# A change to a kernel

A Trainium2 kernel in raw Bass. Each change is traced through the code before it is run; then its result is given, and at the end why.

## The inputs

From the reference program:

~~~python
D_MODEL = 1024
BATCH = 1
SEQ = 256
DEPTH = 2
DEC_BATCH = 8
DEC_SEQ = 1
PAST_LEN = 2048
PAGE_SIZE = 128
N_EVEN = (DEPTH + 1) // 2
N_ODD = DEPTH // 2
MIX_WIDTH = D_MODEL
GLA_HEADS = 4
GLA_VALUE = MIX_WIDTH // 2
GLA_DV = GLA_VALUE // GLA_HEADS
GLA_DK = GLA_DV // 2
GLA_LOWRANK = 16
GATE_NORMALIZER = 16.0
GLA_CHUNK = 64
CONV_CH = MIX_WIDTH - GLA_VALUE
CONV_K = 3
IN0_WIDTHS = (GLA_HEADS * GLA_DK, GLA_HEADS * GLA_DK, GLA_VALUE, GLA_VALUE, GLA_LOWRANK,
              CONV_CH, CONV_CH, CONV_CH)
IN0_DIM = sum(IN0_WIDTHS)
S5_WIDTH = D_MODEL
S5_GROUP = 16
S5_GROUPS = S5_WIDTH // S5_GROUP
S5_STATE = 64
D_FF = 11 * 256
N_EXPERTS = 8
TOP_K = 2
D_FF_EXPERT = 7 * D_MODEL // 2
EPS = 1e-6
kernel_name = "hybrid_gla_shortconv_s5_moe_decode_step"
~~~

The reference program's inputs, by name, type and shape:

~~~text
x_prompt: float32 [1, 256, 1024]
x_sample: float32 [8, 1, 1024]
c_prompt: float32 [1, 1024]
c_sample: float32 [8, 1024]
state_gla: float32 [8, 1, 4, 64, 128]
state_conv: float32 [8, 1, 2, 512]
state_s5_re: float32 [8, 1, 64, 64]
state_s5_im: float32 [8, 1, 64, 64]
w_ada: float32 [2, 1024, 6144]
b_ada: float32 [2, 6144]
g_norm: float32 [2, 4, 1024]
w_in0: float32 [1, 1024, 3088]
w_gate_up: float32 [1, 16, 256]
b_gate_up: float32 [1, 256]
g_head_norm: float32 [1, 128]
w_conv: float32 [1, 3, 512]
w_out0: float32 [1, 1024, 1024]
w_ffn_gate: float32 [1, 1024, 2816]
w_ffn_up: float32 [1, 1024, 2816]
w_ffn_down: float32 [1, 2816, 1024]
w_in1: float32 [1, 1024, 1024]
s5_a_re: float32 [1, 64, 64]
s5_a_im: float32 [1, 64, 64]
s5_log_dt: float32 [1, 64]
s5_b_re: float32 [1, 64, 64, 16]
s5_b_im: float32 [1, 64, 64, 16]
s5_c_re: float32 [1, 64, 16, 64]
s5_c_im: float32 [1, 64, 16, 64]
s5_d: float32 [1, 64, 16]
w_glu: float32 [1, 1024, 2048]
w_router: float32 [1, 1024, 8]
w_exp_gate: float32 [1, 8, 1024, 3584]
w_exp_up: float32 [1, 8, 1024, 3584]
w_exp_down: float32 [1, 8, 3584, 1024]
~~~

## The kernel

This version passes the check below. Parts that the changes do not touch are left out, as marked.

~~~python
from contextlib import ExitStack
import numpy as np
import concourse.bass as bass
from concourse import mybir
ALU = mybir.AluOpType
ACT = mybir.ActivationFunctionType
AX = mybir.AxisListType
F32 = mybir.dt.float32
F32R = mybir.dt.float32r
I32 = mybir.dt.int32
P = 128
D = 1024
KT = D // P
TP = 256
NS = 8
T = TP + NS
NC = 1 + NS
# ... lines 18 to 21 left out
FF = 2816
FT = FF // P
EXPERTS = 8
FFE = 3584
W = 512
NCHK = FFE // W
S5T = 32
EPS = 1e-6
PIECE = KT * W
RING = 3
HALF = PIECE // 2
# ... lines 33 to 40 left out
N_IN0 = 24
IN0_COLS = [0, 512, 1024, 1552, 2064, 2576]
GLR_COL = 1536
TILES, _n = {}, 0
for _name, _count in (("ada0", 12), ("glr", 1), ("in0", N_IN0), ("ada1a", 4), ("gla", H), ("out0", KT),
# ... lines 46 to 53 stand in the diff
                 s5_d, w_glu, w_router, w_exp_gate, w_exp_up, w_exp_down,
                 y_prompt, y_sample, gla_prompt, conv_prompt, s5_re_prompt, s5_im_prompt,
                 gla_sample, conv_sample, s5_re_sample, s5_im_sample):
    with ExitStack() as ctx:
        ctx.enter_context(nc.allow_non_contiguous_dma(reason="small vectors and states"))
        def sb(name, shape, dt=F32):
            return ctx.enter_context(nc.sbuf_tensor(name, shape, dt))
        def sem(name):
            return ctx.enter_context(nc.semaphore(name))
        ring = [sb(f"ring{i}", [P, PIECE]) for i in range(RING)]
        w_hi = [sb(f"w_hi{i}", [P, HALF], F32R) for i in range(3)]
        w_lo = [sb(f"w_lo{i}", [P, HALF], F32R) for i in range(3)]
        parts = sb("parts", [P, 2 * KT * T], F32R)
        xT = sb("xT", [P, KT, T])
        hT = sb("hT", [P, KT, T])
        fT = sb("fT", [P, KT, T])
# ... lines 70 to 82 left out
        modrow = sb("modrow", [NC, W])
# ... lines 84 to 92 left out
        bank = [ctx.enter_context(nc.psum_tensor(f"bank{i}", [P, W], F32)) for i in range(8)]
        row_bank, ms_bank = bank[5], bank[6]
        def tile_bank(n):
            return bank[0 if TILES["ada1b"] <= n < TILES["glu"] else n % 4]
# ... lines 97 to 102 left out
        def view(at, *shape, rows=P):
            assert at + int(np.prod(shape)) <= ARENA
            return shaped(arena[0:rows, at:at + int(np.prod(shape))], shape)
        sq_flat = sq[:, :, :].rearrange("p a b -> p (a b)")
        fT_flat = fT[:, :, :].rearrange("p a b -> p (a b)")
# ... lines 108 to 111 left out
        xrow = view(0, 3, D)
        crow = view(3072, D, rows=NC)
# ... lines 114 to 117 left out
        v_tok = view(V * T, 2, W)
# ... lines 119 to 121 left out
        attn = view(6600, 2, W)
# ... lines 123 to 135 left out
        vs_tok = hT[0:NS, 0:2, :].rearrange("p a b -> p (a b)")[:, 0:512]
        hid = view(0, FT, T)
        silu_g = view(FT * T, 4, T)
        up_c = view((FT + 4) * T, 4, T)
# ... lines 140 to 143 left out
        c_pad = view(4928, 2, W)
        xri = [view(at, 2, T) for at in (5952, 6480, 12080)]
        c_raw = view(7920, 2, KT * 64)
        bb = view(8944, 2, W)
        b_raw = view(9968, 2, W)
        s_in = view(9968, 2, NS, S5T)
        s_out = view(9968 + W, 2, NS, S5T)
# ... lines 151 to 159 left out
        zg_sig = view(5952, 4, T)
        out_rows = view(11568, 2, P, rows=S5T)
        s_out_rows = view(11824, 4, P)
        x_tok = view(0, 3, D)
        def two(at, *shape):
            n = int(np.prod(shape))
            return [shaped(parts[:, at + n * i:at + n * i + n], shape) for i in range(2)]
        xg = two(0, KT, P)
        g_act = view(4096, 2, W)
        h_act = view(5120, 2, W)
        h_t = [two(2048 + 2 * W * i, W) for i in range(2)]
        y_job = view(7168, 2, W)
# ... lines 172 to 175 left out
        before = view(9352, P)
# ... lines 177 to 189 left out
        earlier = view(10344, EXPERTS, EXPERTS)
# ... lines 191 to 194 left out
        over_e = view(10472, EXPERTS)
        lot_base = view(10480, 16)
        lot_expert = view(10496, 16)
        over_tmp = view(10512, 16)
        over_base = view(10528, 1)
# ... lines 200 to 205 stand in the diff
            sem(n) for n in ("consts_ready", "v_step", "p_step", "a_step", "t_step"))
        start_t, start_copied, cs_ready = (sem(n) for n in ("start_t", "start_copied", "cs_ready"))
        acc_full, acc_free, row_t, mod_ready = (sem(n) for n in ("acc_full", "acc_free", "row_t", "mod_ready"))
        sq_ready, ms_ready, inv_ready, rstd_ready, h_ready, x_ready = (
            sem(n) for n in ("sq_ready", "ms_ready", "inv_ready", "rstd_ready", "h_ready", "x_ready"))
        z_full, z_copied, gate_parts, b_ready, exps_ready, kd_ready, qk_ready = (
            sem(n) for n in ("z_full", "z_copied", "gate_parts", "b_ready", "exps_ready", "kd_ready", "qk_ready"))
        tok_full, tok_copied, att_full, att_masked, ds_full, s_ready = (
            sem(n) for n in ("tok_full", "tok_copied", "att_full", "att_masked", "ds_full", "s_ready"))
        spread_ready, kv_full, kv_added, mixed_o, mixed_y, conv_u = (
            sem(n) for n in ("spread_ready", "kv_full", "kv_added", "mixed_o", "mixed_y", "conv_u"))
        osq_ready, oms_ready, oinv_ready, orstd_ready = (
            sem(n) for n in ("osq_ready", "oms_ready", "oinv_ready", "orstd_ready"))
        s5_loaded, c_raw_loaded, s5_rows_ready, exp_ready, trig_ready, s5_cols_t, s5_cols = (
            sem(n) for n in ("s5_loaded", "c_raw_loaded", "s5_rows_ready", "exp_ready", "trig_ready", "s5_cols_t",
                             "s5_cols"))
        bb_ready, pads_ready, tr_full, tr_copied = (sem(n) for n in ("bb_ready", "pads_ready", "tr_full", "tr_copied"))
        whole_turns, turn_ready, table_ready, bu_full, bu_used, w_ready, z_ready, xre_ready, xim_ready, y_full, y_used = (
            sem(n) for n in ("whole_turns", "turn_ready", "table_ready", "bu_full", "bu_used", "w_ready", "z_ready",
                             "xre_ready", "xim_ready", "y_full", "y_used"))
        last_copied, gelu_ready, s5_t, s5_out, glu_ready, s5_stored = (
            sem(n) for n in ("last_copied", "gelu_ready", "s5_t", "s5_out", "glu_ready", "s5_stored"))
        logits_full, logits_copied, lg_full, xt_full, xt_copied, moe_consts, lg_ready, sel_ready, pos_full, jobs_ready = (
            sem(n) for n in ("logits_full", "logits_copied", "lg_full", "xt_full", "xt_copied", "moe_consts",
                             "lg_ready", "sel_ready", "pos_full", "jobs_ready"))
        first_half_used, hi_ready, lo_ready = (sem(n) for n in ("first_half_used", "hi_ready", "lo_ready"))
        gath_full, xg_hi_ready, xg_lo_ready, gate_full, up_full, g_ready, h_act_ready, ht_full, ht_hi_ready, ht_lo_ready, down_done = (
            sem(n) for n in ("gath_full", "xg_hi_ready", "xg_lo_ready", "gate_full", "up_full", "g_ready", "h_act_ready",
                             "ht_full", "ht_hi_ready", "ht_lo_ready", "down_done"))
        y_ready, pick_ready, pickw_ready, spread_full, spread_copied, back_full, back_added = (
            sem(n) for n in ("y_ready", "pick_ready", "pickw_ready", "spread_full", "spread_copied",
                             "back_full", "back_added"))
        outs_t, outs_copied, y_stored = sem("outs_t"), sem("outs_copied"), sem("y_stored")
        hid_ready, out_done = sem("hid_ready"), sem("out_done")
        def columns(w, c0, n=W):
            return w[:, c0:c0 + n].rearrange("(k p) n -> p k n", p=P), KT, n
        pieces = [columns(w_ada[0], W * i) for i in range(12)]
        pieces += [columns(w_in0[0], c) for c in IN0_COLS]
        pieces += [columns(w_ada[1], W * i) for i in range(4)]
        pieces += [columns(w_out0[0], W * i) for i in range(2)]
        for i in range(0, FF, W):
            n = min(W, FF - i)
            pieces += [columns(w_ffn_gate[0], i, n), columns(w_ffn_up[0], i, n)]
        for i in range(4):
            for half in range(2):
                rows = w_ffn_down[0][half * FF // 2:(half + 1) * FF // 2, 256 * i:256 * i + 256]
                pieces.append((rows.rearrange("(k p) n -> p k n", p=P), FT // 2, 256))
        pieces += [columns(w_in1[0], W * i) for i in range(2)]
        pieces += [columns(w_ada[1], W * i) for i in range(4, 12)]
        for i in range(2):
# ... lines 256 to 264 stand in the diff
            return ring[i % RING][:, 0:k * n].rearrange("p (k n) -> p k n", n=n)
        NPIECES = len(pieces)
        DENSE_HALVES = 0
        kinds = [("gate", 0), ("up", 0)]
        for c in range(1, NCHK):
            kinds += [("gate", c), ("up", c), ("down", c - 1)]
# ... lines 271 to 281 stand in the diff
            return NH * j + DENSE_HALVES + h + 1
        def half_free(eng, j, h):
            kind, c = kinds[h // 2]
            if h % 2 == 0:
                eng.wait_ge(first_half_used, EXPERT_PIECES * j + h // 2 + 1)
# ... lines 287 to 300 stand in the diff
            with eng.Fori(0, EXPERTS) as j:
                body(j)
            eng.wait_ge(jobs_ready, 2)
            more = eng.value_load(tabi[0:1, 0:1], min_val=0, max_val=OVER)
            with eng.If(more > 0):
                with eng.Fori(0, more) as k:
                    body(k + EXPERTS)
            return more + EXPERTS
        block = ctx.enter_context(nc.Block())
        @block.sync
        def _(sp):
            for i, (src, k, n) in enumerate(pieces):
# ... lines 313 to 356 stand in the diff
                else:
                    sp.dma_start(y_sample[:, 0, :], x_tok[0:NS, b, :]).then_inc(y_stored, 16)
            sp.wait_ge(y_stored, 48)
        @block.gpsimd
        def _(pool):
# ... lines 362 to 370 left out
            pool.memset(mean_d[:, :], 1.0 / D)
# ... lines 372 to 396 left out
            pool.wait_ge(acc_free, TILES["in0"] + N_IN0)
            u = pT[:, CH_C:CH_C + 4, :]
            tmp = pT[:, CH_H:CH_H + 4, :]
            y = hT[:, 4:8, :]
# ... lines 401 to 428 left out
            for i, src in enumerate((s5_a_re, s5_a_im)):
                pool.dma_start(s5_rows[:, i, :], src[0].rearrange("(t g) p -> t (g p)", g=2)).then_inc(s5_loaded, 16)
            pool.dma_start(log_dt[:, 0:2], s5_log_dt[0].rearrange("(t g) -> t g", g=2)).then_inc(s5_loaded, 16)
            for i, src in enumerate((s5_b_re, s5_b_im)):
                pool.dma_start(b_raw[:, i, :].rearrange("q (t i) -> q t i", i=16),
                               src[0].rearrange("(t g) p i -> (g p) t i", g=2)).then_inc(s5_loaded, 16)
            for i, src in enumerate((state_s5_re, state_s5_im)):
                pool.dma_start(s_rows[:, i, :].rearrange("q (h n) -> q h n", h=2),
                               src.rearrange("(h s) n (t g) p -> (s n t) h (g p)", h=2, g=2)).then_inc(s5_loaded, 16)
# ... lines 438 to 440 left out
            for i, src in enumerate((s5_c_re, s5_c_im)):
                pool.dma_start(c_raw[:, i, :].rearrange("q (k p) -> q k p", p=64),
                               src[0].rearrange("(k g) i p -> (g i) k p", g=8)).then_inc(c_raw_loaded, 16)
            pool.wait_ge(c_raw_loaded, 32)
            pool.wait_ge(bb_ready, 1)
            pool.wait_ge(acc_full, TILES["down"] + KT)
# ... lines 447 to 459 left out
            def rotate_re(j):
# ... lines 461 to 464 left out
                pool.tensor_tensor(x[:, 0, 0:TP], x[:, 0, 0:TP], wk[:, 1, :], ALU.subtract).then_inc(xre_ready, 1)
            pads(0)
            for j in range(S5T + 1):
                if j < S5T:
# ... lines 469 to 471 left out
                    pool.tensor_tensor(wk[:, 2, :], wk[:, 2, :], wk[:, 3, :], ALU.subtract).then_inc(w_ready, 1)
# ... lines 473 to 482 left out
            pool.wait_ge(glu_ready, KT)
# ... lines 484 to 504 left out
        def _(act):
# ... lines 506 to 515 left out
            for at, src in ((0, g_norm.rearrange("l j (t p) -> (l j t) p", p=P)),
# ... lines 517 to 520 left out
                act.dma_start(rawB[at:at + src.shape[0], :], src).then_inc(vec_loaded, 16)
# ... lines 522 to 524 left out
            def evac(out, func=ACT.Copy, rows=P, n=T, **more):
                act.wait_ge(acc_full, tile[0] + 1)
                act.activation(out, tile_bank(tile[0])[0:rows, 0:n], func, **more).then_inc(acc_free, 1)
                tile[0] += 1
            def ada(i):
                if i:
                    act.wait_ge(row_t, i)
                evac(modrow[:, :], rows=NC, n=W)
            def norm(src):
                act.activation(sq[:, :, :], src[:, :, :], ACT.Square).then_inc(sq_ready, 1)
# ... lines 535 to 539 left out
            def last_states(j):
                act.wait_ge(xre_ready, j + 1)
                act.wait_ge(xim_ready, j + 1)
                act.activation(s_last[:, :, j], xri[j % 3][:, :, TP - 1], ACT.Copy)
                act.activation(s_out[:, :, :, j], xri[j % 3][:, :, TP:T], ACT.Copy).then_inc(last_copied, 1)
            act.wait_ge(start_t, 1)
            act.activation(csT[:, :, :].rearrange("p k c -> p (k c)"), bank[4][:, 0:KT * NC], ACT.Silu)\
# ... lines 547 to 551 left out
            evac(pT[0:LOWRANK, GLR, :], rows=LOWRANK)
            for t in range(N_IN0):
                if t < K_:
                    evac(pT[:, t, :], scale=0.125)
                elif OG <= t < CH_H:
                    evac(pT[:, t, :], ACT.Silu)
                else:
                    evac(pT[:, t, :])
# ... lines 560 to 574 left out
            for h in range(H):
                evac(oT[:, h, :])
            act.wait_ge(acc_free, TILES["gla"] + H)
# ... lines 578 to 580 left out
            act.wait_ge(kv_added, 2 * H)
            act.wait_ge(out_done, 16 * 12)
            for t in range(KT):
                evac(fT[:, t, :])
            act.wait_ge(acc_free, TILES["out0"] + KT)
# ... lines 586 to 597 stand in the diff
                    act.activation(R("mag"), R("dr"), ACT.Exp).then_inc(exp_ready, 1)
                    act.wait_ge(s5_rows_ready, 2)
                    act.activation(R("sin"), R("turns"), ACT.Sin, scale=TWO_PI)
                    step(act.activation(R("cos"), R("turns"), ACT.Abs))
                    act.activation(R("cos"), R("cos"), ACT.Sin, scale=-TWO_PI, bias=half_pi[0:S5T, :])\
                        .then_inc(trig_ready, 1)
            for t in range(KT):
                evac(fT[:, t, :])
            act.wait_ge(acc_free, TILES["down"] + KT)
            norm(fT)
            act.wait_ge(x_ready, 3)
            norm(xT)
            for t in range(KT):
                evac(uT[:, t, :])
            def copies(k):
                for n in range(3):
# ... lines 614 to 618 left out
                    act.activation(out, bank[7][:, 0:out.shape[1]], ACT.Copy).then_inc(tr_copied, 1)
# ... lines 620 to 657 left out
            act.activation(hT[:, :, :], hT[:, :, :], ACT.Gelu_apprx_tanh).then_inc(gelu_ready, 1)
            for i in range(2):
                act.wait_ge(s5_t, i + 1)
                if i == 0:
                    act.activation(out_rows.rearrange("q a b -> q (a b)"), bank[1][0:S5T, 0:256], ACT.Copy)\
                        .then_inc(s5_out, 1)
# ... lines 664 to 674 stand in the diff
            norm(xT)
            act.wait_ge(logits_full, 1)
            act.activation(logits_t, bank[7][0:EXPERTS, 0:T], ACT.Copy).then_inc(logits_copied, 1)
            for n in range(6):
                rows = P if n < 4 else NS
                act.wait_ge(xt_full, n + 1)
                if n >= 4:
                    act.wait_ge(moe_consts, 1)
                act.activation(x_tok[0:rows, n // 2, W * (n % 2):W * (n % 2) + W], bank[n % 4][0:rows, :], ACT.Copy)\
# ... lines 684 to 686 left out
            def xg_hi(j):
                for half in range(2):
                    act.wait_ge(gath_full, 2 * j + half + 1)
                    act.activation(xg[0][:, 4 * half:4 * half + 4, :].rearrange("q a b -> q (a b)"),
                                   bank[7 if half == 0 else 2][:, :], ACT.Copy).then_inc(xg_hi_ready, 1)
# ... lines 692 to 694 left out
            def job(j):
                def ht_hi(c):
                    act.wait_ge(ht_full, NCHK * j + c + 1)
                    act.activation(h_t[c % 2][0], bank[6][:, :], ACT.Copy).then_inc(ht_hi_ready, 1)
                for m, (kind, c) in enumerate(kinds):
                    for h in (2 * m, 2 * m + 1):
                        half_free(act, j, h)
                        split_hi(act, *half_after(j, h))
                    if kind == "gate":
                        if c >= 2:
                            act.wait_ge(h_act_ready, NCHK * j + c - 1)
                        act.activation(g_act[:, c % 2, :], bank[2 * (c % 2)][:, :], ACT.Silu).then_inc(g_ready, 1)
# ... lines 707 to 714 stand in the diff
            njobs = for_jobs(act, job)
            act.wait_ge(back_added, KT * njobs + KT)
            norm(fT)
        @block.vector
        def _(dve):
# ... lines 720 to 732 left out
            def coefs(l, part, which):
                g = [bview(vecB[:, (4 * l + 2 * part + j) * KT:(4 * l + 2 * part + j + 1) * KT], [P, KT, NC], 2)
                     for j in range(2)]
                at = 24 * part
                if which == "pre":
                    step(dve.scalar_tensor_tensor(out=coefA[2 * l + part][:, :, :], in0=modT[l][:, at + 8:at + 16, :],
                                                  scalar=1.0, in1=g[0], op0=ALU.add, op1=ALU.mult))
                else:
                    step(dve.tensor_tensor(coefG[2 * l + part][:, :, :], modT[l][:, at + 16:at + 24, :], g[1],
# ... lines 742 to 748 left out
            def pre(l, part):
# ... lines 750 to 752 left out
                for k in range(KT):
                    dve.tensor_scalar(hT[:, k, 0:TP], sq[:, k, 0:TP], A[:, k, 0:1], B[:, k, 0:1], ALU.mult, ALU.add)
                step(dve.tensor_tensor(hT[:, :, TP:T], sq[:, :, TP:T], A[:, :, 1:NC], ALU.mult))
                dve.tensor_tensor(hT[:, :, TP:T], hT[:, :, TP:T], B[:, :, 1:NC], ALU.add).then_inc(h_ready, 1)
            def post(l, part):
                inverse()
                G = coefG[2 * l + part]
                step(dve.tensor_tensor(sq[:, :, :], fT[:, :, :], bview(rstd[:, :], [P, KT, T], 1), ALU.mult))
# ... lines 761 to 783 left out
            step(dve.scalar_tensor_tensor(out=z_gate, in0=e_pos, scalar=0.0, in1=e_neg, op0=ALU.min, op1=ALU.subtract))
# ... lines 785 to 789 left out
            for a in range(2):
                b4 = b_cum[:, a, 0:TP].rearrange("p (c t) -> p c t", t=CH)
                ins = dve.tensor_tensor(e_dec[:, a, :].rearrange("p (c t) -> p c t", t=CH),
                                        b4[:, :, CH - 1:CH].broadcast_to([P, NCH, CH]), b4, ALU.subtract)
# ... lines 794 to 814 left out
            for c in range(NCH):
                src = bank[(4, 6, 7, 4)[c]]
# ... lines 817 to 819 left out
                for h in range(H):
                    rows, a = slice(64 * (h % 2), 64 * (h % 2) + 64), h // 2
                    new, add = s_chunk[rows, c, a, :], src[rows, P * h:P * h + P]
# ... lines 823 to 849 left out
            for h in range(H):
                src = bank[5][:, 128:128 + T] if h == 3 else bank[(6, 7, 4)[h]][:, 0:T]
                ins = dve.tensor_scalar(head_rstd[:, h, :], src, 1.0 / P, EPS, ALU.mult, ALU.add)
# ... lines 853 to 856 left out
            dve.scalar_tensor_tensor(out=hT[:, 0:H, :], in0=oT, scalar=vecB[:, 78:79], in1=pT[:, OG:OG + 4, :],
# ... lines 858 to 863 left out
            def prepare(part):
                V = dve
                if part == 0:
# ... lines 867 to 872 left out
                    step(V.tensor_scalar(R("tmp"), R("th"), MAGIC, MAGIC, ALU.add, ALU.subtract))
                    step(V.tensor_tensor(R("turns"), R("th"), R("tmp"), ALU.subtract))
                    step(V.tensor_scalar(R("hi"), R("turns"), 3072.0, 3072.0, ALU.add, ALU.subtract))
                    V.tensor_tensor(R("lo"), R("turns"), R("hi"), ALU.subtract).then_inc(s5_rows_ready, 1)
# ... lines 877 to 880 left out
                else:
# ... lines 882 to 888 left out
                    step(V.tensor_tensor(R("fre"), R("fre"), R("tmp"), ALU.add))
                    V.tensor_tensor(R("fim"), R("abim"), R("are"), ALU.mult)
                    step(V.tensor_tensor(R("tmp"), R("cos"), R("aim"), ALU.mult))
                    step(V.tensor_tensor(R("fim"), R("fim"), R("tmp"), ALU.subtract))
# ... lines 893 to 899 stand in the diff
                if t == 12:
                    prepare(1)
            dve.wait_ge(s5_cols_t, 1)
            dve.tensor_copy(cols.rearrange("q a b -> q (a b)"), bank[7][:, 0:256]).then_inc(s5_cols, 1)
# ... lines 904 to 911 left out
            dve.tensor_tensor(new[0], new[0], raw[1], ALU.subtract)
# ... lines 913 to 921 left out
            dve.tensor_tensor(s_in[:, 0, :, :], s_in[:, 0, :, :], s_out[:, 0, :, :], ALU.subtract)
# ... lines 923 to 929 left out
            def rest(j):
                dve.wait_ge(whole_turns, j + 1)
                t = turn[j % 2]
                step(dve.scalar_tensor_tensor(out=t, in0=steps_t, scalar=cols[:, 6, j:j + 1], in1=t,
                                              op0=ALU.mult, op1=ALU.subtract))
# ... lines 935 to 963 left out
            def s5_y(k):
                dve.wait_ge(y_full, 4 * k + 4)
                dve.scalar_tensor_tensor(out=hT[:, k, :], in0=uT[:, k, :], scalar=vecB[:, 79 + k:80 + k],
# ... lines 967 to 983 left out
            mod_rows(22)
            mod_rows(23)
            dve.wait_ge(mod_ready, 24)
            coefs(1, 0, "post")
# ... lines 988 to 994 stand in the diff
            pre(1, 1)
            dve.memset(fT[:, :, :], 0.0)
            dve.wait_ge(moe_consts, 1)
            dve.wait_ge(lg_full, 1)
# ... lines 999 to 1005 left out
            dve.tensor_tensor(ex, lg, bview(m_tok, [P, 3, EXPERTS], 2), ALU.subtract).then_inc(lg_ready, 1)
# ... lines 1007 to 1024 left out
            def picks(j):
                for b in range(3):
                    ins = dve.tensor_scalar(pick[:, b, :], slots, job_slot[:, b, bass.ds(j, 1)], None, ALU.is_equal)
# ... lines 1028 to 1036 left out
            step(dve.tensor_tensor(over_at, over_pos, over_f, ALU.subtract))
            for k in range(OVER):
# ... lines 1039 to 1048 left out
                step(dve.tensor_scalar(job_slot[:, :, EXPERTS + k], m_tok, over_base, None, ALU.subtract))
# ... lines 1050 to 1053 left out
            def xg_lo(j):
                for half in range(2):
                    dve.wait_ge(xg_hi_ready, 2 * j + half + 1)
                    hi, lo = (xg[i][:, 4 * half:4 * half + 4, :].rearrange("q a b -> q (a b)") for i in range(2))
                    dve.tensor_tensor(lo, bank[7 if half == 0 else 2][:, :], hi.bitcast(F32), ALU.subtract)\
                        .then_inc(xg_lo_ready, 1)
# ... lines 1060 to 1062 left out
            def back(j):
                for k in range(KT):
                    dve.wait_ge(back_full, KT * j + k + 1)
                    dve.tensor_tensor(fT[:, k, :], fT[:, k, :], bank[7 - k % 2][:, 0:T], ALU.add).then_inc(back_added, 1)
            def job(j):
                def ht_lo(c):
                    dve.wait_ge(ht_hi_ready, NCHK * j + c + 1)
                    dve.tensor_tensor(h_t[c % 2][1], bank[6][:, :], h_t[c % 2][0].bitcast(F32), ALU.subtract)\
                        .then_inc(ht_lo_ready, 1)
                for m, (kind, c) in enumerate(kinds):
# ... lines 1073 to 1075 left out
                    if (kind, c) == ("gate", 0):
                        back(j)
                    if kind == "gate" and c:
                        ht_lo(c - 1)
                    if kind == "up":
                        dve.wait_ge(g_ready, NCHK * j + c + 1)
                        if c >= 2:
                            dve.wait_ge(ht_full, NCHK * j + c - 1)
                        dve.tensor_tensor(h_act[:, c % 2, :], g_act[:, c % 2, :], bank[2 * (c % 2) + 1][:, :],
                                          ALU.mult).then_inc(h_act_ready, 1)
                    if (kind, c) == ("up", 1):
                        for b in range(3):
                            ins = dve.tensor_scalar(pick_w[:, b, :], slots, job_slot[:, b, bass.ds(j, 1)],
                                                    job_w[:, b, bass.ds(j, 1)], ALU.is_equal, ALU.mult)
                        ins.then_inc(pickw_ready, 1)
                    if (kind, c) == ("down", 2):
                        dve.wait_ge(spread_full, j + 1)
                        dve.tensor_copy(spread, bank[7][:, 0:T]).then_inc(spread_copied, 1)
# ... lines 1094 to 1101 stand in the diff
            for n in range(6):
                rows = P if n < 4 else NS
                dve.wait_ge(outs_t, n + 1)
                dve.tensor_copy(x_tok[0:rows, n // 2, W * (n % 2):W * (n % 2) + W], bank[n % 4][0:rows, :])\
                    .then_inc(outs_copied, 1)
        @block.tensor
        def _(pe):
# ... lines 1109 to 1118 left out
            def next_tile():
                n = tile[0]
                if TILES["ada1b"] <= n <= TILES["glu"]:
                    pe.wait_ge(acc_free, n)
                elif n >= 4:
                    pe.wait_ge(acc_free, n - 3)
                tile[0] += 1
                return tile_bank(n)
            def next_piece():
                i = piece[0]
                pe.wait_ge(ring_loaded[i % RING], 16 * (i // RING + 1))
                piece[0] += 1
                return slot(i)
            def product(out, w, c, src, kts, first, last):
                for j, k in enumerate(kts):
                    ins = mm(out, w[:, j, c:c + P], src[:, k, :], first and j == 0, last and j == len(kts) - 1)
                return ins
            def ada_part(w, out, ks):
                for k in ks:
                    ins = mm(out[0:NC, :], csT[:, k, :], w[:, k, :], k == 0, k == KT - 1)
                if k == KT - 1:
                    ins.then_inc(acc_full, 1)
            def ada(i):
                ada_part(next_piece(), next_tile(), range(KT))
            def ada_rows(i):
                l_tile = (TILES["ada0"] + i) if i < 12 else (TILES["ada1a"] + i - 12 if i < 16 else TILES["ada1b"] + i - 16)
                pe.wait_ge(acc_free, l_tile + 1)
                if i:
                    pe.wait_ge(mod_ready, i)
                for q in range(4):
                    at = 36 * (i % 2) + NC * q
                    ins = pe.transpose(row_bank[:, at:at + NC], modrow[:, P * q:P * q + P], ident[0:NC, 0:NC])
# ... lines 1151 to 1157 left out
            def dense(tiles, src, n_k=KT):
                for t in range(tiles):
                    if t % 4 == 0:
                        w = next_piece()
                    ins = product(next_tile()[:, 0:T], w, P * (t % 4), src, range(n_k), True, True)
                    ins.then_inc(acc_full, 1)
# ... lines 1164 to 1195 left out
            out = next_tile()
            for k in range(KT):
                ins = mm(out[0:LOWRANK, 0:T], glr_w[:, k, :], hT[:, k, :], k == 0, k == KT - 1)
            ins.then_inc(acc_full, 1)
            dense(N_IN0, hT)
# ... lines 1201 to 1220 left out
            for b in range(2):
                for a in range(2):
                    at = TP * b + P * a
                    ins = pe.transpose(bank[7][:, at:at + P], e_dec[:, a, P * b:P * b + P], ident[:, :])
# ... lines 1225 to 1259 left out
            for h in range(H):
                out = next_tile()
# ... lines 1262 to 1270 left out
                ins.then_inc(acc_full, 1)
# ... lines 1272 to 1274 left out
                ins = mm(out, ones[:, :], sq_flat[:, T * h:T * h + T], True, True)
            ins.then_inc(oms_ready, 1)
            pe.wait_ge(mixed_o, 1)
            pe.wait_ge(mixed_y, 1)
            dense(KT, hT)
# ... lines 1280 to 1292 stand in the diff
                                           ident[0:S5T, 0:S5T])
                    ins.then_inc(s5_cols_t, 1)
                    for i in range(2):
                        for h in range(2):
                            at = 256 * i + P * h
                            ins = pe.transpose(bank[4][:, at:at + P], s_rows[:, i, P * h:P * h + P], ident[:, :])
                    ins.then_inc(s5_cols_t, 1)
            for i in range(4):
                outs = [next_tile()[:, 0:T] for _ in range(2)]
                for half in range(2):
                    w = next_piece()
                    kts = range(half * FT // 2, (half + 1) * FT // 2)
                    if i == 0:
                        pe.wait_ge(hid_ready, kts[-1] + 1)
                    for j, out in enumerate(outs):
                        ins = product(out, w, P * j, hid, kts, half == 0, half == 1)
                        if half == 1:
                            ins.then_inc(acc_full, 1)
# ... lines 1311 to 1313 left out
            dense(KT, hT)
            def tr(k):
                pe.wait_ge(pads_ready, k + 1)
                for n in range(3):
                    if k or n:
                        pe.wait_ge(tr_copied, 3 * k + n)
                    src = bb_pad.rearrange("q a b -> q (a b)") if n == 0 else c_pad[:, n - 1, :]
                    for i in range(2 if n == 0 else 4):
                        ins = pe.transpose(bank[7][:, P * i:P * i + P], src[:, P * i:P * i + P], ident[:, :])
# ... lines 1323 to 1345 left out
            pe.wait_ge(acc_free, TILES["in1"] + KT)
            tr(0)
            bu(0)
            for j in range(S5T + 2):
# ... lines 1350 to 1355 left out
                if j < S5T:
                    if j % 4 == 0:
                        ada_w, ada_out = next_piece(), next_tile()
# ... lines 1359 to 1367 left out
            flat = s_out.rearrange("q i s t -> q i (s t)")
            for i in range(2):
                for h in range(2):
                    ins = pe.transpose(bank[2][:, 256 * i + P * h:256 * i + P * h + P], flat[:, i, P * h:P * h + P],
                                       ident[:, :])
# ... lines 1373 to 1383 stand in the diff
            for k in range(KT):
                ins = mm(bank[7][0:EXPERTS, 0:T], router_w[:, k, :], hT[:, k, :], k == 0, k == KT - 1)
            ins.then_inc(logits_full, 1)
            def token_rows(src, n, full):
                b, cols_ = n // 2, slice(P * (n // 2), min(P * (n // 2) + P, T))
                rows = cols_.stop - cols_.start
                for q in range(4):
                    ins = pe.transpose(bank[n % 4][0:rows, P * q:P * q + P], src[:, 4 * (n % 2) + q, cols_], ident[:, :])
                ins.then_inc(full, 1)
            for n in range(4):
                token_rows(hT, n, xt_full)
# ... lines 1395 to 1400 left out
            for n in range(4, 6):
                pe.wait_ge(xt_copied, n - 3)
                token_rows(hT, n, xt_full)
# ... lines 1404 to 1428 left out
            def job(j):
                def hidden(kind, c, full):
                    out = bank[2 * (c % 2) + (kind == "up")]
                    for h in range(2):
                        n = 2 * kinds.index((kind, c)) + h
                        w = [x[half_slot(n)][:, :].rearrange("p (k n) -> p k n", n=W) for x in (w_hi, w_lo)]
                        pe.wait_ge(lo_ready, half_count(j, n))
# ... lines 1436 to 1440 left out
                def turn_h(c):
                    pe.wait_ge(h_act_ready, NCHK * j + c + 1)
                    if c:
                        pe.wait_ge(ht_lo_ready, NCHK * j + c)
                    for q in range(4):
                        ins = pe.transpose(bank[6][:, P * q:P * q + P], h_act[:, c % 2, P * q:P * q + P], ident[:, :])
                    ins.then_inc(ht_full, 1)
                def down(c):
                    pe.wait_ge(ht_lo_ready, NCHK * j + c + 1)
                    for h in range(2):
                        n = 2 * kinds.index(("down", c)) + h
                        w = [x[half_slot(n)][:, :].rearrange("p (k n) -> p k n", n=D) for x in (w_hi, w_lo)]
                        pe.wait_ge(lo_ready, half_count(j, n))
                        for k in range(2):
                            q = 2 * h + k
                            for a, b in ((0, 0), (1, 0), (0, 1)):
                                for half in range(2):
                                    ins = mm(bank[4 + half][:, :], h_t[c % 2][a][:, P * q:P * q + P],
                                             w[b][:, k, W * half:W * half + W], c == q == a == b == 0,
                                             c == NCHK - 1 and q == 3 and b == 1)
                        ins.then_inc(down_done if h else first_half_used, 1)
                pe.wait_ge(xg_lo_ready, 2 * j + 2)
                hidden("gate", 0, gate_full)
                back(j)
                hidden("up", 0, up_full)
                for c in range(1, NCHK):
                    if c >= 2:
                        pe.wait_ge(h_act_ready, NCHK * j + c - 1)
                    hidden("gate", c, gate_full)
                    if c == 1:
                        pe.wait_ge(back_added, KT * j + KT)
                    turn_h(c - 1)
                    hidden("up", c, up_full)
                    down(c - 1)
                    if c == 3:
                        pe.wait_ge(pickw_ready, j + 1)
                        for b in range(3):
                            rows = P if b < 2 else NS
# ... lines 1479 to 1492 stand in the diff
            pe.wait_ge(x_ready, 5)
            for n in range(6):
                if n >= 4:
                    pe.wait_ge(outs_copied, n - 3)
                token_rows(xT, n, outs_t)
_INS = ["x_prompt", "x_sample", "c_prompt", "c_sample", "state_gla", "state_conv", "state_s5_re", "state_s5_im",
        "w_ada", "b_ada", "g_norm", "w_in0", "w_gate_up", "b_gate_up", "g_head_norm", "w_conv", "w_out0",
        "w_ffn_gate", "w_ffn_up", "w_ffn_down", "w_in1", "s5_a_re", "s5_a_im", "s5_log_dt", "s5_b_re", "s5_b_im",
        "s5_c_re", "s5_c_im", "s5_d", "w_glu", "w_router", "w_exp_gate", "w_exp_up", "w_exp_down"]
_OUTS = [((1, TP, D), "float32"), ((NS, 1, D), "float32"), ((1, 1, 4, 64, 128), "float32"),
# ... lines 1503 to 1505 left out
def kernel(**inputs):
# ... lines 1507 to 1512 left out
    for name in _INS:
        a = _np.ascontiguousarray(inputs[name])
        arrays[f"in_{name}_dram"] = a
        args.append(nc.dram_tensor(f"in_{name}_dram", a.shape, _mybir.dt.from_np(a.dtype), kind="ExternalInput").ap())
    for i, (shape, dtype) in enumerate(_OUTS):
        dt = _mybir.dt.from_np(_np.dtype(dtype))
        args.append(nc.dram_tensor(f"out_{i}_dram", shape, dt, kind="ExternalOutput").ap())
# ... lines 1520 to 1522 left out
~~~

## The check

Each version is built for the chip and then run in the instruction-level simulator with its race detector on. The run must end, and the outputs must be finite and agree with the reference within bounds. A version can fail by a data race, a semaphore race, a deadlock, NaN or inf, wrong values, a read of memory that it has not written, or a refusal by the build. The simulator fills memory that was never written with NaN and refuses most reads of bytes that still belong to an earlier tile. The race detector takes semaphore waits and drains, with what follows from them, as order. Queue order serves between TensorE's matmuls and transposes, except in the row-tile case below; on another engine it does not order a compute instruction's write after an earlier compute instruction's read, whatever the distance. It also counts as data races, when nothing orders them, two engines on one PSUM bank and 32-partition quadrant, reads included; two matmuls from different row tiles of one tiling mode into one bank and quadrant; and two Pool instructions in which different Q7 cores both read or both write the same 16 partitions, the cores being counted from each operand's start partition. A wait on an engine's compute instruction covers its earlier compute instructions. Most reads of SBUF or PSUM bytes last written under another tensor's name are refused, padding included.

## Change 1, to the kernel above

~~~diff
--- before.py
+++ after.py
@@ -46,8 +46,10 @@
                       ("ffn", 2 * FT), ("down", KT), ("in1", KT), ("ada1b", 8), ("glu", 2 * KT)):
     TILES[_name] = _n
     _n += _count
+GROUPS = [range(i, min(i + 4, FT)) for i in range(0, FT, 4)]
 ROWS = ["are", "aim", "dr", "th", "turns", "hi", "lo", "mag", "sin", "cos", "abre", "abim", "den", "fre", "fim", "tmp"]
 EXPERT_PIECES = 3 * NCHK
+HALVES = 7
 def hybrid_trunk(nc, x_prompt, x_sample, c_prompt, c_sample, state_gla, state_conv, state_s5_re, state_s5_im,
                  w_ada, b_ada, g_norm, w_in0, w_gate_up, b_gate_up, g_head_norm, w_conv, w_out0, w_ffn_gate,
                  w_ffn_up, w_ffn_down, w_in1, s5_a_re, s5_a_im, s5_log_dt, s5_b_re, s5_b_im, s5_c_re, s5_c_im,
@@ -200,6 +202,7 @@
         tabf = view(10532, 8)
         tmp24 = view(10544, 3, EXPERTS)
         ring_loaded = [sem(f"ring_loaded{i}") for i in range(RING)]
+        half_loaded = [sem(f"half_loaded{i}") for i in range(HALVES)]
         c_loaded, vec_loaded, x_loaded, small_loaded, s0_loaded = (
             sem(n) for n in ("c_loaded", "vec_loaded", "x_loaded", "small_loaded", "s0_loaded"))
         consts_ready, v_step, p_step, a_step, t_step = (
@@ -256,9 +259,9 @@
             pieces += [columns(w_glu[0], W * i), columns(w_glu[0], D + W * i)]
         used = [TILES["ada0"] + i + 1 for i in range(12)] + [TILES["in0"] + 4 * i + 4 for i in range(6)]
         used += [TILES["ada1a"] + i + 1 for i in range(4)] + [TILES["out0"] + 4 * i + 4 for i in range(2)]
-        used += [TILES["ffn"] + min(8 * (i // 2) + 8, 2 * FT) for i in range(12)]
+        used += [TILES["ffn"] + min(8 * (i // 2) + (4, 8)[i % 2], (42, 44)[i % 2]) for i in range(12)]
         used += [TILES["down"] + 2 * (i // 2) + 2 for i in range(8)] + [TILES["in1"] + 4 * i + 4 for i in range(2)]
-        used += [TILES["ada1b"] + i + 1 for i in range(8)] + [TILES["glu"] + 8 * (i // 2) + 8 for i in range(4)]
+        used += [TILES["ada1b"] + i + 1 for i in range(8)] + [TILES["glu"] + 4 * i + 4 for i in range(4)]
         assert len(used) == len(pieces)
         def slot(i):
             _, k, n = pieces[i]
@@ -271,11 +274,10 @@
         kinds.append(("down", NCHK - 1))
         released = {"gate": gate_full, "up": up_full, "down": down_done}
         NH = 2 * EXPERT_PIECES
-        def expert_slot(m):
-            n = D if kinds[m][0] == "down" else W
-            return ring[(NPIECES + m) % RING][:, :].rearrange("p (k n) -> p k n", n=n)
-        def expert_count(j, m):
-            return 16 * (EXPERT_PIECES // RING) * j + 16 * ((NPIECES + m) // RING + 1)
+        half_ring = [ring[(NPIECES + i // 2) % RING][:, HALF * (i % 2):HALF * (i % 2) + HALF] for i in range(2 * RING)]
+        half_ring.append(hT[:, :, :].rearrange("p a b -> p (a b)")[:, 0:HALF])
+        def loaded_count(j, h):
+            return 16 * (NH // HALVES) * j + 16 * (h // HALVES + 1)
         def half_slot(h):
             return (DENSE_HALVES + h) % 3
         def half_count(j, h):
@@ -287,14 +289,12 @@
             else:
                 eng.wait_ge(released[kind], NCHK * j + c + 1)
         def split_hi(act, j, h):
-            act.wait_ge(ring_loaded[(NPIECES + h // 2) % RING], expert_count(j, h // 2))
-            src = ring[(NPIECES + h // 2) % RING][:, HALF * (h % 2):HALF * (h % 2) + HALF]
-            act.activation(w_hi[half_slot(h)][:, :], src, ACT.Copy).then_inc(hi_ready, 1)
+            act.wait_ge(half_loaded[h % HALVES], loaded_count(j, h))
+            act.activation(w_hi[half_slot(h)][:, :], half_ring[h % HALVES], ACT.Copy).then_inc(hi_ready, 1)
         def split_lo(dve, j, h):
             dve.wait_ge(hi_ready, half_count(j, h))
-            src = ring[(NPIECES + h // 2) % RING][:, HALF * (h % 2):HALF * (h % 2) + HALF]
-            dve.tensor_tensor(w_lo[half_slot(h)][:, :], src, w_hi[half_slot(h)][:, :].bitcast(F32), ALU.subtract)\
-                .then_inc(lo_ready, 1)
+            dve.tensor_tensor(w_lo[half_slot(h)][:, :], half_ring[h % HALVES], w_hi[half_slot(h)][:, :].bitcast(F32),
+                              ALU.subtract).then_inc(lo_ready, 1)
         def half_after(j, h):
             return (j, h + 3) if h + 3 < NH else (j + 1, h + 3 - NH)
         def for_jobs(eng, body):
@@ -313,44 +313,51 @@
                 if i >= RING:
                     sp.wait_ge(acc_full, used[i - RING])
                 sp.dma_start(slot(i), src).then_inc(ring_loaded[i % RING], 16)
-            def load(j, m, e, first=False):
+            def load(j, h, e, first=False):
                 if not first:
-                    sp.wait_ge(lo_ready, half_count(j, 2 * (m - RING) + 1))
+                    sp.wait_ge(lo_ready, half_count(j, h - HALVES))
+                elif h < 2 * RING:
+                    sp.wait_ge(acc_full, used[NPIECES - RING + h // 2])
                 else:
-                    sp.wait_ge(acc_full, used[NPIECES - RING + m])
-                kind, c = kinds[m]
+                    sp.wait_ge(xt_full, 6)
+                kind, c = kinds[h // 2]
                 if kind == "down":
-                    rows = w_exp_down[0].rearrange("e f n -> (e f) n")[bass.ds(e * FFE + W * c, W), :]
+                    at = W * c + W // 2 * (h % 2)
+                    rows = w_exp_down[0].rearrange("e f n -> (e f) n")[bass.ds(e * FFE + at, W // 2), :]
                     src = rows.rearrange("(k p) n -> p k n", p=P)
                 else:
                     w = w_exp_gate if kind == "gate" else w_exp_up
-                    src = w[0][bass.ds(e, 1), :, W * c:W * c + W].rearrange("e (k p) n -> p (e k) n", p=P)
-                sp.dma_start(expert_slot(m), src).then_inc(ring_loaded[(NPIECES + m) % RING], 16)
+                    at = D // 2 * (h % 2)
+                    rows = w[0].rearrange("e f n -> (e f) n")[bass.ds(e * D + at, D // 2), W * c:W * c + W]
+                    src = rows.rearrange("(k p) n -> p k n", p=P)
+                to = half_ring[h % HALVES].rearrange("p (k n) -> p k n", n=D if kind == "down" else W)
+                sp.dma_start(to, src).then_inc(half_loaded[h % HALVES], 16)
             def job(j, e, after):
-                for m in range(RING, EXPERT_PIECES):
-                    load(j, m, e)
-                for m in range(RING):
-                    load(j + 1, m, after)
+                for h in range(HALVES, NH):
+                    load(j, h, e)
+                for h in range(HALVES):
+                    load(j + 1, h, after)
             def expert_of(n):
                 return sp.value_load(tabi[0:1, bass.ds(n + 1, 1)], min_val=0, max_val=EXPERTS - 1)
-            for m in range(RING):
-                load(0, m, 0, first=True)
+            for h in range(HALVES):
+                load(0, h, 0, first=True)
             with sp.Fori(0, EXPERTS - 1) as j:
                 job(j, j, j + 1)
             sp.wait_ge(jobs_ready, 2)
             more = sp.value_load(tabi[0:1, 0:1], min_val=0, max_val=OVER)
-            for m in range(RING, EXPERT_PIECES):
-                load(EXPERTS - 1, m, EXPERTS - 1)
+            for h in range(HALVES, NH):
+                load(EXPERTS - 1, h, EXPERTS - 1)
             after = expert_of(0)
-            for m in range(RING):
-                load(EXPERTS, m, after)
+            for h in range(HALVES):
+                load(EXPERTS, h, after)
             with sp.If(more > 0):
                 with sp.Fori(0, more) as k:
                     job(k + EXPERTS, expert_of(k), expert_of(k + 1))
             njobs = more + EXPERTS
-            ends = [sp.snap(expert_count(njobs, m)) for m in range(RING)]
+            end = sp.snap(loaded_count(njobs, 0))
             for b in range(3):
-                sp.wait_ge(ring_loaded[(NPIECES + b) % RING], ends[b])
+                for h in range(3 * b, min(3 * b + 3, HALVES)):
+                    sp.wait_ge(half_loaded[h], end)
                 sp.wait_ge(outs_copied, 2 * b + 2)
                 if b < 2:
                     sp.dma_start(y_prompt[0, P * b:P * b + P, :], x_tok[:, b, :]).then_inc(y_stored, 16)
@@ -586,12 +593,14 @@
             norm(fT)
             act.wait_ge(x_ready, 2)
             norm(xT)
-            for t in range(FT):
-                if t >= 4:
-                    act.wait_ge(hid_ready, t - 3)
-                evac(silu_g[:, t % 4, :], ACT.Silu)
-                evac(up_c[:, t % 4, :])
-                if t == 8:
+            for group in GROUPS:
+                for t in group:
+                    if t >= 4:
+                        act.wait_ge(hid_ready, t - 3)
+                    evac(silu_g[:, t % 4, :], ACT.Silu)
+                for t in group:
+                    evac(up_c[:, t % 4, :])
+                if 8 in group:
                     act.wait_ge(s5_loaded, 16 * 7)
                     act.activation(log_dt[:, 2:4], log_dt[:, 0:2], ACT.Exp).then_inc(exp_ready, 1)
                     act.wait_ge(s5_rows_ready, 1)
@@ -664,11 +673,13 @@
                 else:
                     act.activation(s_out_rows.rearrange("q a b -> q (a b)"), bank[2][:, :], ACT.Copy)\
                         .then_inc(s5_out, 1)
-            for t in range(KT):
-                evac(fT[:, t, :])
-                if t >= 4:
-                    act.wait_ge(glu_ready, t - 3)
-                evac(zg_sig[:, t % 4, :], ACT.Sigmoid)
+            for group in (range(0, 4), range(4, 8)):
+                for t in group:
+                    evac(fT[:, t, :])
+                for t in group:
+                    if t >= 4:
+                        act.wait_ge(glu_ready, t - 3)
+                    evac(zg_sig[:, t % 4, :], ACT.Sigmoid)
             act.wait_ge(glu_ready, KT)
             norm(fT)
             act.wait_ge(x_ready, 4)
@@ -707,8 +718,8 @@
                         if c:
                             ht_hi(c - 1)
                     if (kind, c) == ("down", NCHK - 2):
+                        ht_hi(NCHK - 1)
                         xg_hi(j + 1)
-                        ht_hi(NCHK - 1)
                 for half in range(2):
                     ins = act.activation(y_job[:, half, :], bank[4 + half][:, :], ACT.Copy)
                 ins.then_inc(y_ready, 1)
@@ -893,7 +904,8 @@
                     V.tensor_tensor(R("fre"), R("fre"), R("den"), ALU.mult)
                     V.tensor_tensor(R("fim"), R("fim"), R("den"), ALU.mult).then_inc(s5_rows_ready, 1)
             for t in range(FT):
-                dve.wait_ge(acc_free, TILES["ffn"] + 2 * t + 2)
+                group = GROUPS[t // 4]
+                dve.wait_ge(acc_free, TILES["ffn"] + group[0] + len(group) + t + 1)
                 dve.tensor_tensor(hid[:, t, :], silu_g[:, t % 4, :], up_c[:, t % 4, :], ALU.mult).then_inc(hid_ready, 1)
                 if t == 8:
                     prepare(0)
@@ -988,7 +1000,7 @@
             coefs(1, 1, "pre")
             coefs(1, 1, "post")
             for t in range(KT):
-                dve.wait_ge(acc_free, TILES["glu"] + 2 * t + 2)
+                dve.wait_ge(acc_free, TILES["glu"] + 4 * (t // 4) + 4 + t + 1)
                 dve.tensor_tensor(fT[:, t, :], fT[:, t, :], zg_sig[:, t % 4, :], ALU.mult).then_inc(glu_ready, 1)
             post(1, 0)
             dve.wait_ge(x_ready, 4)
@@ -1094,8 +1106,8 @@
                     if (kind, c) == ("down", 3):
                         picks(j + 1)
                     if (kind, c) == ("down", NCHK - 2):
+                        ht_lo(NCHK - 1)
                         xg_lo(j + 1)
-                        ht_lo(NCHK - 1)
             njobs = for_jobs(dve, job)
             back(njobs)
             post(1, 1)
@@ -1280,13 +1292,12 @@
             mean_square()
             mean_square()
             pe.wait_ge(h_ready, 2)
-            for t in range(FT):
-                if t % 4 == 0:
-                    w_gate, w_up = next_piece(), next_piece()
-                product(next_tile()[:, 0:T], w_gate, P * (t % 4), hT, range(KT), True, True).then_inc(acc_full, 1)
-                ins = product(next_tile()[:, 0:T], w_up, P * (t % 4), hT, range(KT), True, True)
-                ins.then_inc(acc_full, 1)
-                if t == 16:
+            for group in GROUPS:
+                for _ in ("gate", "up"):
+                    w = next_piece()
+                    for t in group:
+                        product(next_tile()[:, 0:T], w, P * (t % 4), hT, range(KT), True, True).then_inc(acc_full, 1)
+                if 16 in group:
                     pe.wait_ge(s5_rows_ready, 3)
                     for i, name in enumerate(("mag", "abre", "abim", "fre", "fim", "turns", "hi", "lo")):
                         ins = pe.transpose(bank[7][:, S5T * i:S5T * i + S5T], s5_rows[:, ROWS.index(name), :],
@@ -1373,11 +1384,7 @@
             ins.then_inc(s5_t, 1)
             pe.wait_ge(gelu_ready, 1)
             pe.wait_ge(s5_out, 2)
-            for t in range(KT):
-                if t % 4 == 0:
-                    w_a, w_g = next_piece(), next_piece()
-                for w in (w_a, w_g):
-                    product(next_tile()[:, 0:T], w, P * (t % 4), hT, range(KT), True, True).then_inc(acc_full, 1)
+            dense(2 * KT, hT)
             mean_square()
             mean_square()
             pe.wait_ge(h_ready, 4)
@@ -1479,14 +1486,15 @@
                             ins = pe.transpose(bank[7][:, P * b:P * b + rows], pick_w[0:rows, b, :],
                                                ident[0:rows, 0:rows])
                         ins.then_inc(spread_full, 1)
+                turn_h(NCHK - 1)
                 pe.wait_ge(spread_copied, j + 1)
                 gather(j + 1)
-                turn_h(NCHK - 1)
                 down(NCHK - 1)
             pe.wait_ge(xt_copied, 6)
             pe.wait_ge(jobs_ready, 2)
             gather(0)
             njobs = for_jobs(pe, job)
+            pe.wait_ge(xg_lo_ready, 2 * njobs + 2)
             back(njobs)
             pe.wait_ge(back_added, KT * njobs + KT)
             mean_square()
~~~

### Trace

1. The hunks in order.
 - `GROUPS` (22 tiles as 4,4,4,4,4,2) and `HALVES = 7`.
 - Seven semaphores `half_loaded`.
 - `used` for the ffn and glu pieces.
 - `half_ring` (six ring halves plus 2048 columns of `hT`) and `loaded_count`.
 - `split_hi` and `split_lo` read `half_ring`.
 - SP loads halves, 42 a job, and ends on seven waits.
 - ACT evacuates the ffn by groups (`silu_g`, `up_c`) and the glu by groups (`fT`, `zg_sig`).
 - ACT swaps `ht_hi(NCHK - 1)` and `xg_hi(j + 1)`.
 - DVE gets new `acc_free` counts for `hid` and glu, and the `ht_lo`/`xg_lo` swap.
 - PE runs the ffn by groups, the glu by `dense(2 * KT, hT)`, `turn_h(6)` ahead of `gather(j+1)`, and one new wait before `back(njobs)`.

2. Piece numbers. 12+6+4+2+12+8+2+8+4 gives NPIECES = 58. Ffn pieces alternate gate, up. `used` for i=0..11 gives 4, 8, 12, ..., 40, then min(44,42)=42 and min(48,44)=44. PE runs gates 0..3 on piece 0 (count 4), ups on piece 1 (count 8). The last group has two gates (tiles 40, 41, count 42) and two ups (count 44). Its 256-column pieces are sliced at 0 and 128. Each count is the last reader of its piece. Glu: `dense` takes a piece every four tiles, so counts 4, 8, 12, 16 match `4 * i + 4`.

3. Ffn evacuation. Does DVE's count name the right tile? Group g starts at ffn tile 8g, and up t is tile 8g + len + (t-4g), so the count is 4g + len + t + 1. That is the printed formula: t=0 gives 5, t=11 gives 24, t=21 gives 20+2+22=44. Does `up_c` get overwritten early? For group 4..7 the silu loop has waited for `hid_ready` 1..4 before any up is evacuated, so products 0..3 have read both slots. The last group waits for 17 and 18, enough for slots 0 and 1. Closed.

4. Can the grouped order deadlock around the S5 preparation? ACT now issues the `log_dt` Exp after the evacuations of 8..11. Silu 11 needs `hid_ready` 8, products 0..7. DVE reaches `prepare(0)` only after product 8, so those are done. The ups 8..11 need only PE, whose tiles wait for `acc_free` n-3. ACT then meets `s5_rows_ready` 1 and 2 from `prepare(0)`, while DVE waits only for ACT steps that follow no later product. Silu 12 wants `hid_ready` 9, already given. `prepare(1)` follows product 12, whose inputs come out of group 3; silu 15 wants 12, products 0..11. PE waits `s5_rows_ready` 3 after tile group 16..19, with nothing in that chain needing the last group. Its transposes go to banks 7 and 4, away from banks 0..3. The opening waits of `prepare` are left out; the printed increments form no cycle.

5. Glu evacuation. Sigmoid tile t of group g is glu + 8g + 4 + (t-4g), count 4g + 4 + t + 1, as printed: t=0 gives 5, t=7 gives 16. Sigmoid 4 waits `glu_ready` 1, so slot 0 of `zg_sig` was read. `fT[4..7]` are written before their own products. `next_tile` order and the bank 0 to bank 1 transition are unchanged, tile 121 waiting for `acc_free` 121. Banks 1 and 2 were released by `s5_out` 2.

6. Half slots. 58 % 3 = 1, so halves 0,1 are in ring[1], 2,3 in ring[2], 4,5 in ring[0], 6 in `hT`. The last dense pieces 55, 56, 57 lie in rings 1, 2, 0, and the first loads wait `used[55 + h // 2]`, the right pieces. `hT` has 8*264 = 2112 columns, 2048 used. A half is 4x512 or 2x1024 elements. A gate half starts at row e*1024 + 512*(h%2), and a down half at e*3584 + 512c + 256*(h%2). These equal the halves of the old whole pieces, and the largest row ends at 8192 for e=7.

7. Counts of `half_loaded`. 42/7 = 6 loads per slot per job. Half 0 waits 16, half 20 (slot 6) 48, half 41 (slot 6) 96, half 0 of job 1 112: all consistent. Refill: load(j,7) waits `lo_ready` 42j+1, the split of half 0; load(j+1,0) waits 42(j+1)-6 = 42j+36, half 35, slot 0; load(j+1,6) waits 42(j+1), half 41, slot 6. `lo_ready` follows `hi_ready`, so both readers are done, and each slot has one DMA in flight. The Trainium skill's DMA page asks for one semaphore per in-flight slot and the full 16; both hold. At the end every slot has 96*njobs + 16, which is `loaded_count(njobs, 0)` for all seven.

8. Is `hT` still live when half 6 lands? SP waits `xt_full` 6, set by the last transpose out of `hT`; PE's earlier router products are covered. DVE's writes in `pre(1, 1)` precede `h_ready`, which those PE reads need. Later printed code reads `xT`, `fT`, `sq`, `x_tok`; `post` writes through `sq`. `vs_tok` is a GLA-phase view. Arena views 8192 to 9352 leave 1160 columns and are not `hT`. Hidden lines might read `hT`, but no printed line does. The bytes keep the name `hT`, so no foreign-name read arises. No deadlock either: `xt_full` 6 needs no expert half.

9. Swap at a job's end. PE order is now down(5), turn_h(6), gather(j+1), down(6). turn_h(6) waits `h_act_ready` 7j+7 and `ht_lo_ready` 7j+6, so bank 6 was read. ACT `ht_hi(6)` waits `ht_full`, which is after down(4), so `h_t[0]` is free. `xg_hi(j+1)` waits `gath_full`, behind hidden("up", 6), so `xg` is free. Gather writes banks 7 and 2: bank 7 after `spread_copied`, and bank 2 after gate 5's Silu, ordered through `h_act_ready` 7j+6 in turn_h(5). down(6) then needs `ht_lo_ready` 7j+7, given before DVE waits for the gather. No cycle.

10. Did `ht_lo(6)` formerly cover the reads of `xg_lo`? It did: down(6) waited on it. Now bank 7 may still be read when down(6) runs in banks 4 and 5, which is harmless. The next job opens with `xg_lo_ready` 2j+2 before `back(j)` writes banks 7 and 6. After the last job the added wait 2*njobs+2 does the same before `back(njobs)`. Bank 6 is covered by down(6)'s own wait. Closed.

11. Splits around the swap. At m=19 ACT splits halves (j,41) and (j+1,0), before `ht_hi(6)`. Half (j+1,0) needs lo of half 35, done long before. At m=20 ACT needs `first_half_used` from down(6), whose halves 40 and 41 are already split. No stall. SP's extra dynamic addresses are of the same kind as the old down loads. Seven more semaphores bring the printed names to roughly 120, under the 256 on the core, of which some are reserved.

12. Weighing. No fault is found. The riskiest new access is the DMA into `hT`, closed by `sp.wait_ge(xt_full, 6)`; next is bank 7 in the last `back`, closed by the new `xg_lo_ready` wait. Residual doubt lies in omitted lines that might use `hT` late, and in SP register use. The forecast is a pass.

Verdict before the run: it passes the check (chance of passing: 88 in 100).

### Result

The version passed the check.

## Why change 1 passed

A near version failed with a data race:

~~~text
PsumBankConflict: PSUM bank conflict (core 0): PE WRITE(bank7) and the earlier DVE READ(bank7) both use PSUM bank 7, partitions 0-31, and nothing orders them: the earlier instruction is DVE instruction #1409 and engine PE is only synchronized with DVE instructions through #1408.
Prior Instruction I-5081 : DVE TensorTensor wait:S[xg_hi_ready]>=R[DVE_tmp_5078] out=[dt.float32r@parts_set+1024:[[4224, 128], [1, 512]]] in=[dt.float32@bank7_set:[[512, 128], [1, 512]], dt.float32@parts_set:[[4224, 128], [1, 512]]] op=AluOpType.subtract  update:S[xg_lo_ready]++1
[cut]
~~~

From that version to this one:

~~~diff
--- before.py
+++ after.py
@@ -1495,4 +1495,5 @@
             gather(0)
             njobs = for_jobs(pe, job)
+            pe.wait_ge(xg_lo_ready, 2 * njobs + 2)
             back(njobs)
             pe.wait_ge(back_added, KT * njobs + KT)
~~~

The weakest point is the last `back(njobs)` on PE, which writes `bank[7 - k % 2]`. DVE's `xg_lo(njobs)` still reads bank 7 for its first half. With `ht_lo(NCHK - 1)` now ahead of `xg_lo(j + 1)`, the wait in `down(NCHK - 1)` on `ht_lo_ready` no longer covers that read. In the kernel before the change, `ht_lo` stood after `xg_lo`, so the same wait covered it. Inside the job loop the opening `pe.wait_ge(xg_lo_ready, 2 * j + 2)` orders it, but after the last job only the added `pe.wait_ge(xg_lo_ready, 2 * njobs + 2)` does.

The near version lacks only that line. Its message names the DVE TensorTensor that updates `xg_lo_ready`, reads bank 7 and writes `parts` at 1024, which is the first half's `lo`. It says PE is synchronized only through #1408, likely `ht_lo(NCHK - 1)`. The PE write is not identified; likely it is the first product of `back(njobs)`.

The deciding rule is that two engines on one PSUM bank and quadrant need an order. The message and the Trainium skill's PSUM page both give it.

The trace in hindsight. The forecast was right. Step 10 decided it: it saw that `ht_lo(6)` "formerly" covered the bank 7 read and named the new wait. One figure is loose: step 6's "the largest row ends at 8192" holds for the gate and up rows only. The down rows end at 7*3584 + 3584 = 28672, which is also the end of their tensor, so the conclusion stands. Step 4 rested on left-out opening waits of `prepare`, and step 6's sequel in step 8 on left-out lines that might use `hT` late. The pass settles both doubts for the simulator, along with SP's register use in step 12; a chip run is not run.

To carry over. When two evacuations on one engine swap places, find each later wait that covered the moved read only because it came last, including the code after the loop, and check that a wait that covers the moved read, such as one on its own semaphore, precedes the next write to its PSUM bank.
